# A change to a kernel

A Trainium2 kernel in raw Bass. Each change is traced through the code before it is run; then its result is given, and at the end why.

## The inputs

From the reference program:

~~~python
D_MODEL = 1024
BATCH = 1
SEQ = 512
DEPTH = 1
CHUNK = 64
Q_BLOCK = 128
HEAD_DIM = 64
N_HEADS_SPARSE = 8
N_HEADS_SB = 8
W_SPARSE = N_HEADS_SPARSE * HEAD_DIM
W_SB = N_HEADS_SB * HEAD_DIM
N_IDX_HEADS = 8
IDX_DIM = 64
INDEX_TOPK = 256
N_BUCKETS = 32
MAX_DISTANCE = 128
D_FF = -(-8 * D_MODEL // (3 * 256)) * 256
RMS_EPS = 1e-6
IN_SIZES = (W_SPARSE, W_SPARSE, W_SPARSE,
            N_IDX_HEADS * IDX_DIM, IDX_DIM, N_IDX_HEADS,
            W_SB, W_SB, W_SB,
            D_MODEL, D_MODEL)
IN_WIDTH = sum(IN_SIZES)
kernel_name = 'hybrid_dsa_stickbreaking_block'
_drawn_inputs = setup_inputs
def setup_inputs(seed: int = 0) -> dict:
    key = jax.random.key(seed)
    ks = jax.random.split(key, 16)
    f32 = jnp.float32
    def w(k, shape, fan_in):
        return jax.random.normal(k, shape, f32) * fan_in ** -0.5
    def gain(k):
        return 1.0 + 0.05 * jax.random.normal(k, (DEPTH, D_MODEL), f32)
    return {
        'x': jax.random.normal(ks[0], (BATCH, SEQ, D_MODEL), f32),
        'w_in': w(ks[1], (DEPTH, D_MODEL, IN_WIDTH), D_MODEL),
        'w_branch_sparse': w(ks[2], (DEPTH, W_SPARSE, D_MODEL), W_SPARSE),
        'w_branch_sb': w(ks[3], (DEPTH, W_SB, D_MODEL), W_SB),
        'w_out': w(ks[4], (DEPTH, D_MODEL, D_MODEL), D_MODEL),
        'w_gate_up': w(ks[5], (DEPTH, D_MODEL, 2 * D_FF), D_MODEL),
        'w_down': w(ks[6], (DEPTH, D_FF, D_MODEL), D_FF),
        'g_pre_mix': gain(ks[7]),
        'g_post_mix': gain(ks[8]),
        'g_pre_ffn': gain(ks[9]),
        'g_post_ffn': gain(ks[10]),
        'rel_bias': 0.5 * jax.random.normal(ks[11], (N_BUCKETS, N_HEADS_SPARSE), f32),
    }
def setup_inputs(seed=0):
    import zlib
    import numpy as np
    out = dict(_drawn_inputs(seed))
    spreads = {}
    factors = {}
    for name, (base, spread) in spreads.items():
        noise = np.random.default_rng([zlib.crc32(name.encode()), seed]).standard_normal(out[name].shape)
        drawn = base * np.exp(spread * noise) if base else spread * noise
        out[name] = __import__('jax').numpy.asarray(drawn.astype(out[name].dtype))
    for name, factor in factors.items():
        out[name] = (out[name] * factor).astype(out[name].dtype)
    return out
~~~

## The kernel

This version passes the check below. Parts that the changes do not touch are left out, as marked.

~~~python
import math
from contextlib import ExitStack
import numpy as np
import concourse.bass as bass
from concourse import mybir
F32 = mybir.dt.float32
F32R = mybir.dt.float32r
ACT = mybir.ActivationFunctionType
ALU = mybir.AluOpType
P = 128
D, S = 1024, 512
KC = D // P
TB = S // P
HD = 64
HEADS = 8
PAIRS = HEADS // 2
CHUNK = 64
TOPK = min(256, S // 4)
FF = -(-8 * D // (3 * 256)) * 256
FC = FF // P
EPS = 1e-6
BUCKETS, MAX_DISTANCE = 32, 128
W = HEADS * HD
COL_QA, COL_KA, COL_VA, COL_QI = 0, W, 2 * W, 3 * W
# ... lines 25 to 29 left out
KW = HD + HEADS
T_QI = 0
# ... lines 32 to 35 left out
T_MIX = T_GA + KC
T_OUT = T_MIX + 2 * KC
T_UP = T_OUT + KC
T_DOWN = T_UP + 2 * FC
T_END = T_DOWN + FC
PACK = {4: 0, 3: 512, 1: 896, 2: 1024}
# ... lines 42 to 48 stand in the diff
    exact = half // 2
    n = abs(rel)
    if n >= exact:
        ratio = np.float32(np.log(np.float32(n) / np.float32(exact))) / np.float32(math.log(MAX_DISTANCE / exact))
        n = min(half - 1, exact + int(ratio * np.float32(half - exact)))
    return (half if rel > 0 else 0) + n
def bias_runs():
    runs = []
    for e in range(383):
        b = t5_bucket(e - 255)
        if runs and runs[-1][0] == b:
            runs[-1][2] = e + 1
        else:
            runs.append([b, e, e + 1])
    runs[-1][2] = 384
    return runs
def build(nc, x, w_in, w_branch_sparse, w_branch_sb, w_out, w_gate_up, w_down,
          g_pre_mix, g_post_mix, g_pre_ffn, g_post_ffn, rel_bias, out):
    ctx = ExitStack()
    def sem(name):
        return ctx.enter_context(nc.semaphore(name))
    top = [0]
    def sb(name, cols, dt=F32, rows=P):
        shape = [rows] + (list(cols) if isinstance(cols, (list, tuple)) else [cols])
        t = nc.alloc_sbuf_tensor_at(name, shape, dt, offset=base + top[0])
        top[0] += -(-int(np.prod(shape[1:])) * 4 // 32) * 32
        return t
    base = -(-nc.sbuf_base // 32) * 32
    h_hi, h_lo = sb("h_hi", [KC, S], F32R), sb("h_lo", [KC, S], F32R)
    raw = sb("raw", [4, 1024])
    w_hi, w_lo = sb("w_hi", [2, 1024], F32R), sb("w_lo", [2, 1024], F32R)
    ident = sb("ident", P)
# ... lines 81 to 89 stand in the diff
    w_tok = sb("w_tok", [TB, HEADS])
    far = sb("far", HEADS)
    row_max, neg_max, p_sum, p_inv = (sb(n, [2, TB]) for n in ("row_max", "neg_max", "p_sum", "p_inv"))
    rel_t = sb("rel_t", BUCKETS, rows=HEADS)
    f_bias = sb("f_bias", 384, rows=HEADS)
    zeros8 = sb("zeros8", 384, rows=HEADS)
# ... lines 96 to 110 left out
    x_in = sb("x_in", [TB, D])
    qi_hi, qi_lo = sb("qi_hi", [PAIRS, S], F32R), sb("qi_lo", [PAIRS, S], F32R)
    ki_hi, ki_lo = sb("ki_hi", S, F32R), sb("ki_lo", S, F32R)
    wi_t = sb("wi_t", S)
    end = max(end, top[0])
    top[0] = zone1 + 4 * (16 * S + TB * 1024)
    kw_raw = sb("kw_raw", [KC, KW])
# ... lines 118 to 130 stand in the diff
    x1 = sb("x1", [TB, D])
    top[0] -= 4 * TB * D
    sig_a, sig_b = sb("sig_a", [2, S]), sb("sig_b", [2, S])
    top[0] += 4 * (TB * D - 4 * S)
    end = max(end, top[0])
    ps = ctx.enter_context(nc.psum_tensor("ps", [P, 8, 512], F32))
    flat = ps[:, :, :].rearrange("p b n -> p (b n)")
    def bank(b, cols=512):
        return ps[:, b, 0:cols]
    Z = [2 * 512, 5 * 512]
    def z(s, a, b):
        return flat[:, Z[s] + a:Z[s] + b]
# ... lines 143 to 149 stand in the diff
    raw_in, whi, wlo, tile_done = sem("raw_in"), sem("whi"), sem("wlo"), sem("tile_done")
    acc_free = sem("acc_free")
    sq, va, sd, rs = ([sem(f"{n}{k}") for k in range(4)] for n in ("sq", "va", "sd", "rs"))
    xn, tr_done, hhi, hlo = sem("xn"), sem("tr_done"), sem("hhi"), sem("hlo")
    const, const_gp, const_ve, tri_in = sem("const"), sem("const_gp"), sem("const_ve"), sem("tri_in")
    kwhi, kwlo, kw_done, kihi, kilo, ki_dup, wi_done, wtok = (
        sem(n) for n in ("kwhi", "kwlo", "kw_done", "kihi", "kilo", "ki_dup", "wi_done", "wtok"))
    qihi = sem("qihi")
    iz, irelu, iacc = sem("iz"), sem("irelu"), sem("iacc")
    tk_max, tk_rep, mask_done = sem("tk_max"), sem("tk_rep"), sem("mask_done")
    v_done, va_out, vb_out = sem("v_done"), sem("va_out"), sem("vb_out")
    passed = sem("passed")
    qkhi, qklo, vhi, vlo = sem("qkhi"), sem("qklo"), sem("vhi"), sem("vlo")
    zdone, soft, s_ok, ahi, alo, cdone, edone, odone, ohi, olo = (
        sem(n) for n in ("zdone", "soft", "s_ok", "ahi", "alo", "cdone", "edone", "odone", "ohi", "olo"))
    bmask, logits, negmax, pexp, pinv, pnorm, ptr, pthi, ptlo = (
        sem(n) for n in ("bmask", "logits", "negmax", "pexp", "pinv", "pnorm", "ptr", "pthi", "ptlo"))
    sig, gated, mixed, mhi, mlo = (sem(n) for n in ("sig", "gated", "mixed", "mhi", "mlo"))
    kdone, ynorm, x1_dve, x1_pool = sem("kdone"), sem("ynorm"), sem("x1_dve"), sem("x1_pool")
    summed, wsb_in, y_scaled = sem("summed"), sem("wsb_in"), sem("y_scaled")
    silu_done, act_done, dhi, dlo = sem("silu_done"), sem("act_done"), sem("dhi"), sem("dlo")
    x1_in, rows_in, y_done, stored = sem("x1_in"), sem("rows_in"), [sem("y_done0"), sem("y_done1")], sem("stored")
    out_rows = out[0].rearrange("(t p) d -> p t d", p=P)
    x_rows = x[0].rearrange("(t p) d -> p t d", p=P)
    win = w_in[0].rearrange("(c p) n -> p c n", p=P)
# ... lines 175 to 177 left out
    wo = w_out[0].rearrange("(c p) n -> p c n", p=P)
    wd = w_down[0].rearrange("(c p) n -> p c n", p=P)
    block = ctx.enter_context(nc.Block())
    def at(i, n=1):
# ... lines 182 to 191 stand in the diff
                sp.wait_ge(wlo, (d - 1) * 2)
            if not isinstance(d, int) or d >= 1:
                sp.wait_ge(raw_in, d * 32)
            if first:
                first(d, j)
            for u in range(2):
                dst, s = src(raw[:, at((d % 2) * 2 + u), :], j, u)
                sp.dma_start(dst, s).then_inc(raw_in, 16)
        def cols(w, first, step_j, step_u):
            def src(dst, j, u):
                return dst.rearrange("p o (c n) -> p (o c) n", c=KC), w[:, :, at(first + j * step_j + u * step_u, P)]
            return src
# ... lines 204 to 210 stand in the diff
        pair(1, 1, cols(win, COL_QI, 2 * P, P))
        loop(T_QKB, PAIRS, cols(win, COL_QB, P, W))
        sp.wait_ge(f_out, 1)
        sp.dma_start(f_dram, f_bias[:, :]).then_inc(f_out, 16)
        sp.wait_ge(f_out, 17)
        sp.dma_start(f_copies, f_dram.unsqueeze(1).to_broadcast([HEADS, P, 384])).then_inc(f_out, 16)
        def v_rows(dst, j, u):
            d2 = dst.rearrange("p o (s n) -> p (o s) n", s=2)
            rows = w_in[0][at((2 * j + u) * P, P), :]
# ... lines 220 to 223 left out
        sp.wait_ge(f_out, 33)
        pair(T_GA // 2, 0, cols(win, COL_GA, 2 * P, P))
        def toeplitz_rows(j):
            for h in range(2):
                sp.wait_ge(bmask, j * 2 + (h + 1))
# ... lines 229 to 238 left out
        def branch_sb(d, j):
            for u in range(2):
                d2 = raw[:, at((d % 2) * 2 + u), :].rearrange("p o (c n) -> p (o c) n", c=KC)
                sp.dma_start(d2[:, 4:8, :], wbr[1][:, :, at((2 * j + u) * P, P)]).then_inc(wsb_in, 16)
            sp.wait_ge(wsb_in, j * 32 + 32)
# ... lines 244 to 246 left out
        pair(T_OUT // 2 - 1, KC // 2 - 1, branch, branch_sb)
        def rows(w):
            def src(dst, j, u):
                return dst.rearrange("p o n -> p (o n)"), w[at((2 * j + u) * P, P), :]
            return src
        loop(T_OUT, KC // 2, rows(w_out[0]))
        sp.wait_ge(mlo, 2 + KC)
        for t in range(TB):
# ... lines 255 to 264 stand in the diff
    def _(pe):
        mm = nc.tensor.matmul
        def weights(t):
            pe.wait_ge(whi, t + 1)
            pe.wait_ge(wlo, t + 1)
        def chunk_mms(acc, slot, c, first, last, a_hi_, a_lo_):
            whi_c = w_hi[:, slot, c * P:(c + 1) * P]
            wlo_c = w_lo[:, slot, c * P:(c + 1) * P]
            mm(acc, whi_c, a_hi_, start=first, stop=False)
            mm(acc, whi_c, a_lo_, start=False, stop=False)
            return mm(acc, wlo_c, a_hi_, start=False, stop=last)
# ... lines 276 to 281 stand in the diff
            if not isinstance(e, int) or e >= 2:
                pe.wait_ge(acc_free, e - 1)
            proj_part(acc, slot, 0, KC).then_inc(tile_done, 1)
        def token_block(t, slot, act_hi_, act_lo_, first, last):
            for p, (a, w) in enumerate(((act_hi_, w_hi), (act_hi_, w_lo), (act_lo_, w_hi))):
                for n in range(2):
                    ins = mm(bank(2 * t + n), a[:, t * P:(t + 1) * P], w[:, slot, n * 512:(n + 1) * 512],
                             start=first and p == 0, stop=last and p == 2)
            return ins
        def token_tile(slot, act_hi_, act_lo_, first, last, order=range(TB), before=None, signal=None):
# ... lines 292 to 298 left out
        def last_tiles(end, acts):
            weights(end - 2)
            for i, (u, t) in enumerate(((0, 0), (0, 1), (0, 2), (1, 0), (1, 1), (1, 2), (0, 3), (1, 3))):
                if i == 3:
                    weights(end - 1)
                ins = token_block(t, u, *acts[u], False, u == 1)
                if t == TB - 1:
# ... lines 306 to 335 stand in the diff
            ins = mm(ps[:, 7, t * HEADS:(t + 1) * HEADS], wi_t[HD:KW, t * P:(t + 1) * P],
                     ident[HD:KW, HD:KW], start=True, stop=True)
        ins.then_inc(wi_done, 1)
        for h in range(HEADS):
            j, r, s = h // 2, HD * (h % 2), h % 2
            if s == 0:
                pe.wait_ge(acc_free, j + 1)
            if h == 0:
                pe.wait_ge(kilo, 1)
            if h == 1:
                pe.wait_ge(ki_dup, 1)
# ... lines 347 to 349 left out
            for b in (3, 2, 1):
                n = (b + 1) * P
                dst = z(s, PACK[b + 1], PACK[b + 1] + n)
                for p, (q, k) in enumerate(((qi_hi, ki_hi), (qi_hi, ki_lo), (qi_lo, ki_hi))):
                    ins = mm(dst, q[r:r + HD, j, b * P:(b + 1) * P], k[r:r + HD, 0:n],
                             start=p == 0, stop=p == 2)
            ins.then_inc(iz, 1)
# ... lines 357 to 367 stand in the diff
            r = HD * h
            if h == 0:
                pe.wait_ge(qkhi, 2 * j + 2)
                pe.wait_ge(qklo, 2 * j + 2)
# ... lines 372 to 381 left out
        def sb_sums(j, h):
            pe.wait_ge(alo, j * 4 + (2 * h + 1))
            for k in range(TB):
                a = PACK[TB - k]
                for k2 in range(k, TB):
                    n, a2 = (TB - k2) * P, PACK[TB - k2]
                    o = a + (k2 - k) * P
                    for part in (a_hi, a_lo):
                        ins = mm(z(h, o, o + n), (neg_tri if k2 == k else neg_ones)[:, :],
                                 part[:, h, a2:a2 + n], start=False, stop=True, skip_group_check=True)
            ins.then_inc(cdone, 1)
# ... lines 393 to 399 left out
        def pair_tiles(g):
            t, e = T_QKA + g * 2, 3 * PAIRS + g * 2
            def part(u, c0, c1):
                if c0 == 0:
                    weights(t + u)
                    pe.wait_ge(acc_free, e + (u - 1))
                ins = proj_part(bank(u), u, c0, c1)
                if c1 == KC:
                    ins.then_inc(tile_done, 1)
# ... lines 409 to 415 left out
        def sb_iteration(j):
            tile = pair_tiles(j + 1)
            sb_scores(j, 0)
            tile(0, 0, 4)
# ... lines 420 to 427 stand in the diff
            sb_sums(j, 1)
        tile, tile2 = pair_tiles(0), pair_tiles(1)
        pe.wait_ge(va_out, 1)
        tile(0, 0, 6)
# ... lines 432 to 445 left out
        def sp_scores(j, h):
            r = HD * h
            if h == 0:
                pe.wait_ge(qkhi, 2 * (PAIRS + j) + 2)
                pe.wait_ge(qklo, 2 * (PAIRS + j) + 2)
                pe.wait_ge(olo, HEADS + 1)
# ... lines 452 to 458 left out
        def sp_turn(j, h):
            pe.wait_ge(pnorm, 2 * j + h + 1)
            pe.wait_ge(olo, 2 * PAIRS + 2 * j + h + 2)
            for k in range(TB):
                for b in range(k, TB):
                    o, a = PACK[TB - k] + (b - k) * P, PACK[b + 1] + k * P
                    ins = nc.tensor.transpose(z(1, o, o + P), e_buf[:, h, a:a + P], ident[:, :])
            ins.then_inc(ptr, 1)
        def sp_attend(j, h):
            if h == 0:
                pe.wait_ge(vhi, j + (PAIRS + 1))
                pe.wait_ge(vlo, j + (PAIRS + 1))
            pe.wait_ge(ptlo, j * 2 + (h + 1))
# ... lines 472 to 488 stand in the diff
        sp_scores(0, 0)
        sp_iteration(0, True, False)
        with pe.Fori(1, PAIRS - 1) as j:
            sp_iteration(j, False, False)
# ... lines 493 to 497 left out
        def branch_pair(j, first):
            for u in range(2):
                weights(T_MIX + 4 * j + 2 + u)
                pe.wait_ge(mixed, 2 * j + u + 1)
                if first and u == 0:
# ... lines 503 to 505 left out
                    pe.wait_ge(olo, 2 + 2 * HEADS)
                    branch(j, u, 3, 4).then_inc(tile_done, 1)
                else:
                    branch(j, u, 0, 8).then_inc(tile_done, 1)
        def gates(j):
            for u in range(2):
                weights(T_MIX + 4 * j + u)
                pe.wait_ge(sig, 4 * j + (u - 1))
                proj_part(bank(u), u, 0, KC).then_inc(tile_done, 1)
# ... lines 515 to 523 left out
        for c in range(KC - 2):
            pe.wait_ge(mlo, 2 + c + 1)
            weights(T_OUT + c)
            token_tile(c % 2, m_hi[:, c, :], m_lo[:, c, :], c == 0, False,
                       order=(2, 0, 1, 3) if c == 0 else range(TB),
# ... lines 529 to 547 stand in the diff
            pe.wait_ge(dhi, c + 1)
            pe.wait_ge(dlo, c + 1)
        def down(c, u, first):
            ready(c)
            token_tile(u, d_hi[:, u, :], d_lo[:, u, :], first, False).then_inc(tile_done, 1)
# ... lines 553 to 557 left out
        pe.wait_ge(dhi, FC)
        pe.wait_ge(dlo, FC)
        last_tiles(T_END, [(d_hi[:, u, :], d_lo[:, u, :]) for u in range(2)])
    @block.scalar
    def _(sc):
        run = nc.scalar.activation
        def split(d, u):
            sc.wait_ge(raw_in, d * 32 + 32)
            if not isinstance(d, int) or d >= 1:
                sc.wait_ge(tile_done, d * 2 + (u - 1))
            run(w_hi[:, at(u), :], raw[:, at((d % 2) * 2 + u), :], ACT.Copy).then_inc(whi, 1)
        def read_out(t, u, slot, scale):
            sc.wait_ge(tile_done, t + 1)
            run(proj[:, at(slot), :], ps[:, at(u), :], ACT.Copy, scale=scale).then_inc(acc_free, 1)
        def split_qk(g):
            sc.wait_ge(acc_free, g * 2 + (PAIRS + 2))
            if not isinstance(g, int) or g >= 1:
                sc.wait_ge(zdone, g * 2)
            run(q_hi[:, :].unsqueeze(1), proj[:, at(g * 2), :], ACT.Copy).then_inc(qkhi, 1)
            run(k_hi[:, :].unsqueeze(1), proj[:, at(g * 2 + 1), :], ACT.Copy).then_inc(qkhi, 1)
        def split_v(g):
            sc.wait_ge(vb_out, TB)
            if not isinstance(g, int) or g >= 1:
                sc.wait_ge(odone, g * 2)
            run(v_hi[:, :, :], v_tok[:, :, at((g * P + W) % (2 * W), P)], ACT.Copy).then_inc(vhi, 1)
        def square(k, t, src, dst):
            run(dst, src, ACT.Square, accum_out=sumsq[:, k * TB + t:k * TB + t + 1]).then_inc(sq[k], 1)
        def root(k, t):
# ... lines 586 to 611 stand in the diff
        for h in range(HEADS):
            s = h % 2
            sc.wait_ge(iz, h + 1)
            if h >= 2:
                sc.wait_ge(iacc, h - 1)
            run(relu_buf[:, s, 0:PACK[1]], z(s, 0, PACK[1]), ACT.Relu, scale=HD ** -0.5)
            run(relu_buf[:, s, PACK[2]:TRI], z(s, PACK[2], TRI), ACT.Relu, scale=HD ** -0.5).then_inc(irelu, 1)
# ... lines 619 to 625 left out
        for t in range(TB):
            sc.wait_ge(*((v_done, t + 1) if t < TB - 1 else (tile_done, T_V + KC)))
            run(v_tok[:, t, 0:W], bank(2 * t), ACT.Copy).then_inc(va_out, 1)
# ... lines 629 to 634 left out
        def out_hi(i, chunk, h, b):
            r = HD * h
            sc.wait_ge(odone, i + 1)
            run(o_hi[r:r + HD, at(chunk), :], ps[r:r + HD, b:b + 1, :], ACT.Copy).then_inc(ohi, 1)
        def softplus_parts(j, h, steps):
            e = e_buf[:, h, :]
            for i in steps:
                if i == 0:
                    sc.wait_ge(zdone, j * 2 + (h + 1))
                    ins = run(e, z(h, 0, TRI), ACT.Abs)
                else:
                    sc.wait_ge(soft, j * 6 + (3 * h + i))
                    ins = run(e, e, ACT.Exp, scale=-1.0) if i == 1 else run(e, e, ACT.Ln, bias=1.0)
                ins.then_inc(soft, 1)
        def breaks(j, h):
            sc.wait_ge(cdone, j * 2 + (h + 1))
            run(e_buf[:, h, :], z(h, 0, TRI), ACT.Exp).then_inc(edone, 1)
# ... lines 652 to 674 left out
        def softmax(j, h):
            sc.wait_ge(negmax, j * 2 + (h + 1))
# ... lines 677 to 680 left out
        def turned_hi(j, h):
            sc.wait_ge(ptr, j * 2 + (h + 1))
            run(a_hi[:, h, :], z(1, 0, TRI), ACT.Copy).then_inc(pthi, 1)
# ... lines 684 to 713 left out
        def gates(j):
            for u in range(2):
                sc.wait_ge(mlo, j * 2 + (u + 1))
                run(sig_a[:, at(u), :], proj[:, at(j * 2 + u), :], ACT.Sigmoid,
                    scale=HD ** 0.5 if u == 0 else 1.0).then_inc(sig, 1)
            for u in range(2):
                sc.wait_ge(tile_done, j * 4 + (T_MIX + u + 1))
                run(sig_b[:, u, :], bank(u), ACT.Sigmoid).then_inc(sig, 1)
        sc.wait_ge(acc_free, 7 * PAIRS)
# ... lines 723 to 730 left out
        for c in range(KC - 2):
            split((T_OUT + c + 2) // 2, c % 2)
        def square_sum(k, t, end_tile, blocks):
            if t < TB - 1:
                sc.wait_ge(kdone, blocks + t + 1)
            else:
                sc.wait_ge(tile_done, end_tile)
# ... lines 738 to 756 stand in the diff
        def up(j):
            for u in range(2):
                split(j * 2 + (T_UP // 2 + u + 1), 0)
                sc.wait_ge(act_done, j * 2 + (u + 1))
                run(silu[:, u, :], bank(2 * u), ACT.Silu).then_inc(silu_done, 1)
                split(j * 2 + (T_UP // 2 + u + 1), 1)
        with sc.Fori(0, FC // 2 - 1) as j:
# ... lines 764 to 767 left out
        with sc.Fori(0, FC // 2 - 1) as j:
            for u in range(2):
                split(j + (T_DOWN // 2 + 1), u)
                round_act(j * 2 + (u + 2), u)
        nc.scalar.preload_act_table(ACT.Sqrt)
        for t in range(TB):
            square_sum(3, t, T_END, TB - 1)
# ... lines 775 to 780 stand in the diff
                                compare_op=ALU.not_equal, fill=1.0).then_inc(const, 1)
        nc.gpsimd.memset(zeros8[:, :], 0.0).then_inc(const_gp, 1)
        nc.gpsimd.memset(tri_f[:, :], -1.0).then_inc(const_gp, 1)
# ... lines 784 to 793 stand in the diff
        def split_qk(g):
            for i, (lo, hi) in enumerate(((q_lo, q_hi), (k_lo, k_hi))):
                gp.wait_ge(qkhi, g * 2 + (i + 1))
                nc.gpsimd.tensor_tensor(lo[:, :].unsqueeze(1), proj[:, at(g * 2 + i), :], hi[:, :].unsqueeze(1), sub).then_inc(qklo, 1)
        def split_v(g):
            gp.wait_ge(vhi, g + 1)
            nc.gpsimd.tensor_tensor(v_lo[:, :, :], v_tok[:, :, at((g * P + W) % (2 * W), P)], v_hi[:, :, :], sub).then_inc(vlo, 1)
        def bias_and_mask(j, h):
            gp.wait_ge(toep_in[h], j * 16 + 16)
            gp.wait_ge(logits, j * 2 + (h + 1))
            for b in (3, 2, 0, 1):
# ... lines 805 to 807 left out
                ins = nc.gpsimd.tensor_tensor(bias_mask[:, a + near:a + end_], score[:, a + near:a + end_],
                                              toeplitz[:, h, skip:2 * P], ALU.add)
                if near:
                    nc.gpsimd.tensor_tensor(bias_mask[:, a:a + near], score[:, a:a + near],
                                            far[:, at(j * 2 + h)].to_broadcast([P, near]), ALU.add)
            ins.then_inc(bmask, 1)
        gp.sem_inc(bmask, 2)
        split(0, 0)
# ... lines 816 to 821 stand in the diff
        split_qk(0)
        for c in range(KC):
            split((T_V + c + 2) // 2, c % 2)
        split_v(0)
        split(T_QKA // 2 + 1, 0)
        split(T_QKA // 2 + 1, 1)
# ... lines 828 to 835 left out
        gp.wait_ge(mask_done, 1)
# ... lines 837 to 845 left out
        with gp.Fori(0, PAIRS - 1) as j:
            sp_iteration(j, False)
        sp_iteration(PAIRS - 1, True)
        with gp.Fori(T_MIX // 2 + 2, T_UP // 2) as d:
            for u in range(2):
                split(d, u)
        def residual(k, t, done):
# ... lines 853 to 864 stand in the diff
        stt, tt, ts = nc.vector.scalar_tensor_tensor, nc.vector.tensor_tensor, nc.vector.tensor_scalar
        sub = ALU.subtract
        def variance(k, t):
            i = slice(k * TB + t, k * TB + t + 1)
            ve.wait_ge(sq[k], t + 1)
            ts(var[:, i], sumsq[:, i], 1.0 / D, EPS, ALU.mult, ALU.add).then_inc(va[k], 1)
# ... lines 871 to 893 stand in the diff
        nc.vector.tensor_copy(neg_tri[:, :], tri_f[:, :]).then_inc(const_ve, 1)
        nc.vector.memset(ones_f[:, :], -1.0).then_inc(const_ve, 1)
        ve.wait_ge(const, 1)
# ... lines 897 to 909 stand in the diff
        nc.vector.tensor_copy(w_tok[:, :, :].rearrange("p t h -> p (t h)"), ps[:, 7, 0:TB * HEADS]).then_inc(wtok, 1)
        ve.wait_ge(wtok, 1)
        for h in range(HEADS):
            ve.wait_ge(irelu, h + 1)
            for b in (3, 2, 1):
                a, n = PACK[b + 1], (b + 1) * P
                src, w = relu_buf[:, h % 2, a:a + n], w_tok[:, b, h:h + 1]
# ... lines 917 to 923 left out
        ve.wait_ge(iacc, HEADS)
# ... lines 925 to 927 left out
        with ve.Fori(0, TOPK // 8) as r:
            ve.wait_ge(tk_rep, r * 3 + 3)
            ve.sem_inc(passed, 1)
# ... lines 931 to 934 left out
            ve.sem_inc(passed, 1)
# ... lines 936 to 946 left out
        for t in range(TB):
            ve.wait_ge(*((v_done, t + 1) if t < TB - 1 else (tile_done, T_V + KC)))
            nc.vector.tensor_copy(v_tok[:, t, W:2 * W], bank(2 * t + 1)).then_inc(vb_out, 1)
        def split_e(n, h):
            nc.vector.tensor_copy(a_hi[:, h, :], e_buf[:, h, :]).then_inc(ahi, 1)
            ve.wait_ge(ahi, n + 1)
            tt(a_lo[:, h, :], e_buf[:, h, :], a_hi[:, h, :], sub).then_inc(alo, 1)
        def rest_out(n, chunk, h, b):
            r = HD * h
            ve.wait_ge(ohi, n + 1)
            tt(o_lo[r:r + HD, at(chunk), :], ps[r:r + HD, b:b + 1, :], o_hi[r:r + HD, at(chunk), :], sub).then_inc(olo, 1)
        def softplus(j, h, between=None):
            ve.wait_ge(soft, j * 6 + (3 * h + 3))
            stt(e_buf[:, h, :], z(h, 0, TRI), 0.0, e_buf[:, h, :], ALU.max, ALU.add).then_inc(s_ok, 1)
# ... lines 961 to 977 left out
        def logits_and_max(j, h):
            ve.wait_ge(zdone, j * 2 + (HEADS + h + 1))
            ve.wait_ge(bmask, j * 2 + (h + 3))
            ve.sem_inc(passed, 1)
# ... lines 982 to 987 left out
            ts(neg_max[:, h, :], row_max[:, h, :], -1.0, None, ALU.mult).then_inc(negmax, 1)
# ... lines 989 to 996 left out
        def turned_lo(j, h):
            ve.wait_ge(pthi, j * 2 + (h + 1))
            tt(a_lo[:, h, :], z(1, 0, TRI), a_hi[:, h, :], sub).then_inc(ptlo, 1)
# ... lines 1000 to 1019 left out
        with ve.Fori(0, KC // 2) as j:
            for u in range(2):
                ve.wait_ge(sig, j * 4 + (u + 3))
                ve.wait_ge(tile_done, j * 4 + (T_MIX + u + 3))
                tt(sig_a[:, u, :], sig_a[:, u, :], bank(4 * u + 2), ALU.mult).then_inc(gated, 1)
                tt(sig_b[:, u, :], sig_b[:, u, :], bank(4 * u + 3), ALU.mult).then_inc(mixed, 1)
                ve.wait_ge(gated, j * 2 + (u + 1))
                ve.wait_ge(mixed, j * 2 + (u + 3))
                tt(sig_a[:, u, :], sig_a[:, u, :], sig_b[:, u, :], ALU.add).then_inc(summed, 1)
                ve.wait_ge(summed, j * 2 + (u + 1))
                nc.vector.tensor_copy(m_hi[:, at(j * 2 + u), :], sig_a[:, at(u), :]).then_inc(mhi, 1)
                ve.wait_ge(mhi, j * 2 + (u + 1))
                tt(m_lo[:, at(j * 2 + u), :], sig_a[:, at(u), :], m_hi[:, at(j * 2 + u), :], sub).then_inc(mlo, 1)
        def scale_sum(k, norm, t, gain):
# ... lines 1034 to 1053 stand in the diff
                ve.wait_ge(tile_done, j * 4 + (T_UP + 2 * u + 2))
                tt(act[:, at(j * 2 + u), :], silu[:, at(u), :], ps[:, 2 * u + 1:2 * u + 2, :], ALU.mult).then_inc(act_done, 1)
        def rest_act(j):
            for u in range(2):
                ve.wait_ge(dhi, j * 2 + (u + 1))
                tt(d_lo[:, at(u), :], act[:, at(j * 2 + u), :], d_hi[:, at(u), :], sub).then_inc(dlo, 1)
        with ve.Fori(0, FC // 2 - 1) as j:
            up(j)
        rest_act(0)
        up(FC // 2 - 1)
        with ve.Fori(1, FC // 2) as j:
# ... lines 1065 to 1071 stand in the diff
def kernel(**inputs):
    import concourse.bacc as bacc
    from concourse.bass_utils import run_bass_kernel_spmd
    nc = bacc.Bacc("TRN2", target_bir_lowering=False, num_devices=1)
# ... lines 1076 to 1083 left out
~~~

## The check

Each version is built for the chip and then run in the instruction-level simulator with its race detector on. The run must end, and the outputs must be finite and agree with the reference within bounds. A version can fail by a data race, a semaphore race, a deadlock, NaN or inf, wrong values, a read of memory that it has not written, or a refusal by the build. The simulator fills memory that was never written with NaN and refuses most reads of bytes that still belong to an earlier tile.

## Change 1, to the kernel above

~~~diff
--- before.py
+++ after.py
@@ -42,7 +42,6 @@
 TRI = 1280
 REPLACED = -3.4e38
 OUTSIDE = -3.0e38
-FIRST_TURN = (2, 0, 1, 3, 4, 5, 6, 7)
 MASKED = -1.0e30
 def t5_bucket(rel):
     half = BUCKETS // 2
@@ -81,9 +80,6 @@
     big_ident = sb("big_ident", P, F32R)
     neg_tri = sb("neg_tri", P, F32R)
     neg_ones = sb("neg_ones", P, F32R)
-    g_cols = sb("g_cols", 2 * KC)
-    g_pre_col, g_ffn_col = g_cols[:, 0:KC], g_cols[:, KC:2 * KC]
-    gains = sb("gains", P, rows=2 * KC)
     rel_in_rows = sb("rel_in_rows", HEADS, rows=BUCKETS)
     sumsq, var, std, rstd = (sb(n, 4 * TB) for n in ("sumsq", "var", "std", "rstd"))
     max8 = sb("max8", [3, 8])
@@ -118,13 +114,14 @@
     kw_hi, kw_lo = sb("kw_hi", [KC, KW], F32R), sb("kw_lo", [KC, KW], F32R)
     relu_buf = sb("relu_buf", [2, TRI])
     x_square = sb("x_square", D)
+    g_in, one_row = sb("g_in", D, rows=1), sb("one_row", P, rows=1)
     tri_f, ones_f = sb("tri_f", P), sb("ones_f", P)
     top[0] = zone1
     act = sb("act", [FC, S])
     d_hi, d_lo = sb("d_hi", [2, S], F32R), sb("d_lo", [2, S], F32R)
     silu = sb("silu", [2, S])
     y_buf = sb("y_buf", [TB, D])
-    g_mix_row, g_out_row = sb("g_mix_row", D), sb("g_out_row", D)
+    g_mix_row, g_out_row, g_ffn_row = sb("g_mix_row", D), sb("g_out_row", D), sb("g_ffn_row", D)
     assert top[0] <= zone2
     top[0] = zone2
     m_hi, m_lo = sb("m_hi", [KC, S], F32R), sb("m_lo", [KC, S], F32R)
@@ -143,7 +140,7 @@
     f_dram = nc.dram_tensor("f_dram", (HEADS, 384), F32, kind="Internal").ap()
     f_copies = nc.dram_tensor("f_copies", (HEADS, P, 384), F32, kind="Internal").ap()
     x_in_got = [sem(f"x_in_got{t}") for t in range(TB)]
-    small_in = sem("small_in")
+    small_in, first_in = sem("small_in"), sem("first_in")
     kw_in, far_in, f_out = sem("kw_in"), sem("far_in"), sem("f_out")
     small_turned, small_kept = sem("small_turned"), sem("small_kept")
     toep_in = [sem("toep_in0"), sem("toep_in1")]
@@ -182,10 +179,9 @@
         return bass.ds(i, n)
     @block.sync
     def _(sp):
-        sp.dma_start(gains[0:KC, :], g_pre_mix[0].rearrange("(c p) -> c p", p=P)).then_inc(small_in, 16)
-        sp.dma_start(gains[KC:2 * KC, :], g_pre_ffn[0].rearrange("(c p) -> c p", p=P)).then_inc(small_in, 16)
         sp.dma_start(rel_in_rows[:, :], rel_bias).then_inc(small_in, 16)
-        for t in range(TB):
+        sp.dma_start(g_in[:, :], g_pre_mix).then_inc(small_in, 16)
+        for t in range(2):
             sp.dma_start(x_in[:, t, :], x_rows[:, t, :]).then_inc(x_in_got[t], 16)
         def pair(d, j, src, first=None):
             if not isinstance(d, int) or d >= 2:
@@ -204,7 +200,12 @@
         def loop(first_tile, n, src):
             with sp.Fori(0, n) as j:
                 pair(j + first_tile // 2, j, src)
-        pair(0, 0, cols(win, COL_QI, 2 * P, P))
+        first_pair = cols(win, COL_QI, 0, P)
+        sp.dma_start(*first_pair(raw[:, 0:1, :], 0, 0)).then_inc(first_in, 16)
+        for t in range(2, TB):
+            sp.dma_start(x_in[:, t, :], x_rows[:, t, :]).then_inc(x_in_got[t], 16)
+        sp.sem_inc(raw_in, 16)
+        sp.dma_start(*first_pair(raw[:, 1:2, :], 0, 1)).then_inc(raw_in, 16)
         sp.dma_start(kw_raw[:, :, :], win[:, :, COL_KI:COL_KI + KW]).then_inc(kw_in, 16)
         far_bucket = t5_bucket(-MAX_DISTANCE - 1)
         sp.dma_start(far[:, :], rel_bias[far_bucket:far_bucket + 1, :].partition_broadcast(P)).then_inc(far_in, 16)
@@ -255,10 +256,11 @@
             sp.dma_start(x1[:, t, :], x_rows[:, t, :]).then_inc(x1_in, 16)
         sp.dma_start(g_mix_row[:, :], g_post_mix[0:1, :].partition_broadcast(P)).then_inc(rows_in, 16)
         sp.dma_start(g_out_row[:, :], g_post_ffn[0:1, :].partition_broadcast(P)).then_inc(rows_in, 16)
+        sp.dma_start(g_ffn_row[:, :], g_pre_ffn[0:1, :].partition_broadcast(P)).then_inc(rows_in, 16)
         loop(T_UP, FC, cols(wup, 0, P, FF))
         loop(T_DOWN, FC // 2, rows(w_down[0]))
         for t in range(TB):
-            sp.wait_ge(*((y_done[0], t + 1) if t < TB - 1 else (y_done[1], 1)))
+            sp.wait_ge(y_done[t % 2], t // 2 + 1)
             sp.dma_start(out_rows[:, t, :], x1[:, t, :]).then_inc(stored, 16)
         sp.wait_ge(stored, 16 * TB)
     @block.tensor
@@ -276,6 +278,11 @@
         def proj_part(acc, slot, c0, c1):
             for c in range(c0, c1):
                 ins = chunk_mms(acc, slot, c, c == 0, c == KC - 1, h_hi[:, c, :], h_lo[:, c, :])
+            return ins
+        def proj_blocks(slot, t0, t1):
+            for c in range(KC):
+                ins = chunk_mms(bank(slot)[:, t0 * P:t1 * P], slot, c, c == 0, c == KC - 1,
+                                h_hi[:, c, t0 * P:t1 * P], h_lo[:, c, t0 * P:t1 * P])
             return ins
         def proj_tile(t, e, slot, acc):
             weights(t)
@@ -306,30 +313,42 @@
                     ins.then_inc(tile_done, 1)
                 elif u == 1:
                     ins.then_inc(kdone, 1)
-        def turn(k, src, order):
-            for t in range(TB):
-                pe.wait_ge(xn, k * TB + t + 1)
-                for c in order:
-                    ins = nc.tensor.transpose(ps[:, c, t * P:(t + 1) * P], src[:, t, c * P:(c + 1) * P], ident[:, :])
-                    if t == TB - 1:
-                        ins.then_inc(tr_done, 1)
-        pe.wait_ge(const, 1)
-        pe.wait_ge(small_in, 48)
-        mm(ps[:, 7, 0:2 * KC], gains[:, :], ident[0:2 * KC, 0:2 * KC], start=True, stop=True)
-        mm(ps[0:HEADS, 7, 2 * KC:2 * KC + BUCKETS], rel_in_rows[:, :], ident[0:BUCKETS, 0:BUCKETS],
+        def turn(k, t, src):
+            pe.wait_ge(xn, k * TB + t + 1)
+            for c in range(KC):
+                ins = nc.tensor.transpose(bank(2 * t + c // 4)[:, c % 4 * P:(c % 4 + 1) * P],
+                                          src[:, t, c * P:(c + 1) * P], ident[:, :])
+            ins.then_inc(tr_done, 1)
+        def first_tiles(k, t, src, parts):
+            turn(k, 0, src)
+            turn(k, 1, src)
+            for i, (t0, t1) in enumerate(parts):
+                for u in range(2):
+                    if i == 0:
+                        weights(t + u)
+                    pe.wait_ge(hlo, k * TB + t1)
+                    ins = proj_blocks(u, t0, t1)
+                    if i == 0:
+                        turn(k, 2 + u, src)
+                    if t1 == TB:
+                        ins.then_inc(tile_done, 1)
+        pe.wait_ge(const, 2)
+        pe.wait_ge(small_in, 32)
+        for n in range(2):
+            mm(bank(6 + n), one_row[:, :], g_in[:, n * 512:(n + 1) * 512], start=True, stop=True)
+        mm(ps[0:HEADS, 5, 0:BUCKETS], rel_in_rows[:, :], ident[0:BUCKETS, 0:BUCKETS],
            start=True, stop=True).then_inc(small_turned, 1)
-        pe.wait_ge(small_kept, 2)
-        turn(0, x_in, FIRST_TURN)
+        pe.wait_ge(small_kept, 1)
+        first_tiles(0, T_QI, x_in, ((0, 2), (2, 4)))
         pe.wait_ge(kwhi, 1)
         pe.wait_ge(kwlo, 1)
-        for i, c in enumerate(FIRST_TURN):
-            pe.wait_ge(hlo, i + 1)
+        for c in range(KC):
             acc = ps[0:KW, 2, :]
-            mm(acc, kw_hi[:, c, :], h_hi[:, c, :], start=i == 0, stop=False)
+            mm(acc, kw_hi[:, c, :], h_hi[:, c, :], start=c == 0, stop=False)
             mm(acc, kw_hi[:, c, :], h_lo[:, c, :], start=False, stop=False)
-            ins = mm(acc, kw_lo[:, c, :], h_hi[:, c, :], start=False, stop=i == KC - 1)
+            ins = mm(acc, kw_lo[:, c, :], h_hi[:, c, :], start=False, stop=c == KC - 1)
         ins.then_inc(kw_done, 1)
-        for t in range(PAIRS):
+        for t in range(2, PAIRS):
             proj_tile(T_QI + t, t, t % 2, bank(t % 2))
         pe.wait_ge(kihi, 2)
         for t in range(TB):
@@ -357,11 +376,14 @@
         with pe.Fori(0, PAIRS) as j:
             for u in range(2):
                 proj_tile(T_QKB + 2 * j + u, PAIRS + 2 * j + u, u, bank(u))
-        pe.wait_ge(acc_free, PAIRS + 2 * PAIRS)
+        def v_banks(i):
+            if i == TB - 1:
+                pe.wait_ge(acc_free, PAIRS + 2 * PAIRS)
         pe.wait_ge(irelu, HEADS)
         for c in range(KC):
             weights(T_V + c)
             ins = token_tile(c % 2, h_hi[:, c, :], h_lo[:, c, :], c == 0, c == KC - 1,
+                             order=(1, 2, 3, 0) if c == 0 else range(TB), before=v_banks if c == 0 else None,
                              signal=v_done if c == KC - 1 else None)
             ins.then_inc(tile_done, 1)
         def sb_scores(j, h):
@@ -420,8 +442,8 @@
             sb_attend(j - 1, 1)
             tile(0, 4, 7)
             sb_scores(j, 1)
+            sb_sums(j, 0)
             tile(0, 7, 8)
-            sb_sums(j, 0)
             tile(1, 0, 6)
             sb_attend(j, 0)
             tile(1, 6, 8)
@@ -472,17 +494,17 @@
             attend(1, h)
         def sp_iteration(j, first, last):
             tile = pair_tiles(j + (PAIRS + 1))
-            tile(0, 0, 4)
+            tile(0, 0, 5)
             if first:
                 sb_attend(PAIRS - 1, 1)
             else:
                 sp_attend(j - 1, 1)
-            tile(0, 4, 8)
+            tile(0, 5, 8)
             sp_scores(j, 1)
             sp_turn(j, 0)
-            tile(1, 0, 4)
+            tile(1, 0, 5)
             sp_attend(j, 0)
-            tile(1, 4, 8)
+            tile(1, 5, 8)
             if not last:
                 sp_scores(j + 1, 0)
             sp_turn(j, 1)
@@ -529,19 +551,17 @@
                        before=out_banks if c == 0 else None).then_inc(tile_done, 1)
         pe.wait_ge(mlo, 2 + KC)
         last_tiles(T_OUT + KC, [(m_hi[:, c, :], m_lo[:, c, :]) for c in (KC - 2, KC - 1)])
-        pe.wait_ge(ynorm, TB)
-        turn(1, y_buf, range(KC))
-        with pe.Fori(0, FC // 2) as j:
-            for u in range(2):
+        first_tiles(1, T_UP, y_buf, ((0, 2), (2, 3), (3, 4)))
+        def up(j, us):
+            for u in us:
                 for g in range(2):
                     weights(T_UP + 4 * j + 2 * u + g)
                     if g == 0:
                         pe.wait_ge(act_done, 2 * j + u + 1)
-                    for c in range(KC):
-                        if u == 0 and g == 0:
-                            pe.wait_ge(hlo, KC + c + 1)
-                        ins = proj_part(bank(2 * u + g), g, c, c + 1)
-                    ins.then_inc(tile_done, 1)
+                    proj_part(bank(2 * u + g), g, 0, KC).then_inc(tile_done, 1)
+        up(0, (1,))
+        with pe.Fori(1, FC // 2) as j:
+            up(j, (0, 1))
         pe.wait_ge(act_done, 2 + FC)
         def ready(c):
             weights(c + T_DOWN)
@@ -586,26 +606,36 @@
             i = slice(k * TB + t, k * TB + t + 1)
             sc.wait_ge(va[k], t + 1)
             run(std[:, i], var[:, i], ACT.Sqrt).then_inc(sd[k], 1)
-        def round_turned(k, gain, order):
-            for i, c in enumerate(order):
-                sc.wait_ge(tr_done, k * KC + i + 1)
-                run(h_hi[:, c, :], bank(c), ACT.Copy, scale=gain[:, c:c + 1]).then_inc(hhi, 1)
-        for t in range(TB):
+        def block_banks(t):
+            return flat[:, 2 * t * 512:(2 * t + 2) * 512].rearrange("p (c n) -> p c n", n=P)
+        def round_turned(k, t):
+            sc.wait_ge(tr_done, k * TB + t + 1)
+            run(h_hi[:, :, t * P:(t + 1) * P], block_banks(t), ACT.Copy).then_inc(hhi, 1)
+        def square_x(t):
             sc.wait_ge(x_in_got[t], 16)
             if t:
                 sc.wait_ge(sq[0], t)
             square(0, t, x_in[:, t, :], x_square[:, :])
             root(0, t)
-        split(0, 0)
+        nc.scalar.preload_act_table(ACT.Sqrt)
+        square_x(0)
+        square_x(1)
+        sc.wait_ge(first_in, 16)
+        run(w_hi[:, 0, :], raw[:, 0, :], ACT.Copy).then_inc(whi, 1)
+        square_x(2)
+        round_turned(0, 0)
+        square_x(3)
+        round_turned(0, 1)
         split(0, 1)
+        round_turned(0, 2)
+        round_turned(0, 3)
         sc.wait_ge(kw_in, 16)
         run(kw_hi[:, :, :], kw_raw[:, :, :], ACT.Copy).then_inc(kwhi, 1)
-        sc.wait_ge(small_kept, 2)
-        round_turned(0, g_pre_col, FIRST_TURN)
-        sc.wait_ge(kw_done, 1)
-        run(ki_hi[0:HD, :], ps[0:HD, 2, :], ACT.Copy).then_inc(kihi, 1)
-        run(wi_t[HD:KW, :], ps[HD:KW, 2, :], ACT.Copy, scale=float(HEADS) ** -0.5).then_inc(kihi, 1)
         for t in range(PAIRS):
+            if t == 2:
+                sc.wait_ge(kw_done, 1)
+                run(ki_hi[0:HD, :], ps[0:HD, 2, :], ACT.Copy).then_inc(kihi, 1)
+                run(wi_t[HD:KW, :], ps[HD:KW, 2, :], ACT.Copy, scale=float(HEADS) ** -0.5).then_inc(kihi, 1)
             split((t + 2) // 2, t % 2)
             sc.wait_ge(tile_done, t + 1)
             run(qi_hi[:, t, :], bank(t % 2), ACT.Copy).then_inc(qihi, 1)
@@ -738,19 +768,26 @@
             square(k, t, ps[:, 2 * t:2 * t + 2, :].rearrange("p b n -> p (b n)"), y_buf[:, t, :])
             root(k, t)
         def square_x1(t):
-            sc.wait_ge(x1_dve if t == TB - 1 else x1_pool, 1 if t == TB - 1 else t + 1)
+            sc.wait_ge((x1_pool, x1_dve)[t % 2], t // 2 + 1)
             square(2, t, x1[:, t, :], y_buf[:, t, :])
+        nc.scalar.preload_act_table(ACT.Sqrt)
+        for t in range(TB):
+            if t == TB - 1:
+                split(T_UP // 2, 0)
+            square_sum(1, t, T_OUT + KC, 0)
+        for t in range(2):
+            square_x1(t)
             root(2, t)
-        nc.scalar.preload_act_table(ACT.Sqrt)
-        square_sum(1, 0, T_OUT + KC, 0)
-        for t in range(1, TB):
-            square_sum(1, t, T_OUT + KC, 0)
-            square_x1(t - 1)
-        square_x1(TB - 1)
+        split(T_UP // 2, 1)
+        square_x1(2)
+        round_turned(1, 0)
+        round_turned(1, 1)
+        root(2, 2)
+        square_x1(3)
+        root(2, 3)
         nc.scalar.preload_act_table(ACT.Silu)
-        split(T_UP // 2, 0)
-        split(T_UP // 2, 1)
-        round_turned(1, g_ffn_col, range(KC))
+        round_turned(1, 2)
+        round_turned(1, 3)
         def round_act(c, u):
             sc.wait_ge(act_done, c + 3)
             run(d_hi[:, at(u), :], act[:, at(c), :], ACT.Copy).then_inc(dhi, 1)
@@ -775,6 +812,7 @@
     @block.gpsimd
     def _(gp):
         sub = ALU.subtract
+        nc.gpsimd.memset(one_row[:, :], 1.0).then_inc(const, 1)
         nc.gpsimd.memset(ident[:, :], 0.0).then_inc(const_gp, 1)
         gp.wait_ge(const_gp, 1)
         nc.gpsimd.affine_select(ident[:, :], ident[:, :], pattern=[[-1, P]], base=0, channel_multiplier=1,
@@ -784,10 +822,6 @@
         gp.wait_ge(const_gp, 3)
         nc.gpsimd.affine_select(tri_f[:, :], tri_f[:, :], pattern=[[-1, P]], base=0, channel_multiplier=1,
                                 compare_op=ALU.is_ge, fill=0.0).then_inc(tri_in, 1)
-        gp.wait_ge(small_kept, 2)
-        for b, first, last in bias_runs():
-            ins = nc.gpsimd.tensor_scalar(f_bias[:, first:last], zeros8[:, first:last], rel_t[:, b:b + 1], None, ALU.add)
-        ins.then_inc(f_out, 1)
         def split(d, u):
             gp.wait_ge(whi, d * 2 + (u + 1))
             nc.gpsimd.tensor_tensor(w_lo[:, at(u), :], raw[:, at((d % 2) * 2 + u), :], w_hi[:, at(u), :], sub).then_inc(wlo, 1)
@@ -816,6 +850,10 @@
         split(0, 1)
         for t in range(PAIRS):
             split((t + 2) // 2, t % 2)
+        gp.wait_ge(small_kept, 1)
+        for b, first, last in bias_runs():
+            ins = nc.gpsimd.tensor_scalar(f_bias[:, first:last], zeros8[:, first:last], rel_t[:, b:b + 1], None, ALU.add)
+        ins.then_inc(f_out, 1)
         with gp.Fori(T_QKB // 2 + 1, T_V // 2 + 1) as d:
             for u in range(2):
                 split(d, u)
@@ -853,12 +891,12 @@
             gp.wait_ge(ynorm, k * TB + t + 1)
             nc.gpsimd.tensor_tensor(x1[:, t, :], x1[:, t, :], y_buf[:, t, :], ALU.add).then_inc(done, 1)
         gp.wait_ge(x1_in, 16 * TB)
-        for t in range(TB - 1):
+        for t in (0, 2):
             residual(0, t, x1_pool)
         with gp.Fori(T_UP // 2, T_END // 2) as d:
             for u in range(2):
                 split(d, u)
-        for t in range(TB - 1):
+        for t in (0, 2):
             residual(1, t, y_done[0])
     @block.vector
     def _(ve):
@@ -871,23 +909,26 @@
             ve.wait_ge(sd[k], t + 1)
             nc.vector.reciprocal(rstd[:, i], std[:, i]).then_inc(rs[k], 1)
             ve.wait_ge(rs[k], t + 1)
-        def scale_rows(k, t, dst, src, done):
+        def scale_rows(k, t, dst, src, gain):
             variance(k, t)
-            ts(dst, src, rstd[:, k * TB + t:k * TB + t + 1], None, ALU.mult).then_inc(done, 1)
-        def rest_turned(k, gain, order):
-            for i, c in enumerate(order):
-                ve.wait_ge(hhi, k * KC + i + 1)
-                stt(h_lo[:, c, :], bank(c), gain[:, c:c + 1], h_hi[:, c, :], ALU.mult, sub).then_inc(hlo, 1)
+            stt(dst, src, rstd[:, k * TB + t:k * TB + t + 1], gain, ALU.mult, ALU.mult).then_inc(xn, 1)
+        def rest_turned(k, t):
+            ve.wait_ge(hhi, k * TB + t + 1)
+            tt(h_lo[:, :, t * P:(t + 1) * P], flat[:, 2 * t * 512:(2 * t + 2) * 512].rearrange("p (c n) -> p c n", n=P),
+               h_hi[:, :, t * P:(t + 1) * P], sub).then_inc(hlo, 1)
         ve.sem_inc(olo, 2)
         ve.sem_inc(logits, 1)
         ve.sem_inc(mixed, 2)
         ve.sem_inc(mlo, 2)
         ve.sem_inc(act_done, 2)
         ve.wait_ge(small_turned, 1)
-        nc.vector.tensor_copy(g_cols[:, :], ps[:, 7, 0:2 * KC]).then_inc(small_kept, 1)
-        nc.vector.tensor_copy(rel_t[:, :], ps[0:HEADS, 7, 2 * KC:2 * KC + BUCKETS]).then_inc(small_kept, 1)
+        nc.vector.tensor_copy(rel_t[:, :], ps[0:HEADS, 5, 0:BUCKETS]).then_inc(small_kept, 1)
         for t in range(TB):
-            scale_rows(0, t, x_in[:, t, :], x_in[:, t, :], xn)
+            scale_rows(0, t, x_in[:, t, :], x_in[:, t, :], flat[:, 6 * 512:8 * 512])
+            if t >= 2:
+                rest_turned(0, t - 2)
+        rest_turned(0, TB - 2)
+        rest_turned(0, TB - 1)
         ve.wait_ge(kwhi, 1)
         tt(kw_lo[:, :, :], kw_raw[:, :, :], kw_hi[:, :, :], sub).then_inc(kwlo, 1)
         ve.wait_ge(tri_in, 1)
@@ -897,13 +938,13 @@
         ts(big_ident[:, :], ident[:, :], -MASKED, None, ALU.mult).then_inc(const_ve, 1)
         ve.wait_ge(const_ve, 2)
         nc.vector.tensor_copy(neg_ones[:, :], ones_f[:, :]).then_inc(const_ve, 1)
-        rest_turned(0, g_pre_col, FIRST_TURN)
-        ve.wait_ge(kihi, 2)
-        tt(ki_lo[0:HD, :], ps[0:HD, 2, :], ki_hi[0:HD, :], sub).then_inc(kilo, 1)
-        ve.wait_ge(kilo, 1)
-        nc.vector.tensor_copy(ki_hi[HD:P, :], ki_hi[0:HD, :])
-        nc.vector.tensor_copy(ki_lo[HD:P, :], ki_lo[0:HD, :]).then_inc(ki_dup, 1)
         for t in range(PAIRS):
+            if t == 2:
+                ve.wait_ge(kihi, 2)
+                tt(ki_lo[0:HD, :], ps[0:HD, 2, :], ki_hi[0:HD, :], sub).then_inc(kilo, 1)
+                ve.wait_ge(kilo, 1)
+                nc.vector.tensor_copy(ki_hi[HD:P, :], ki_hi[0:HD, :])
+                nc.vector.tensor_copy(ki_lo[HD:P, :], ki_lo[0:HD, :]).then_inc(ki_dup, 1)
             ve.wait_ge(qihi, t + 1)
             tt(qi_lo[:, t, :], bank(t % 2), qi_hi[:, t, :], sub).then_inc(acc_free, 1)
         ve.wait_ge(wi_done, 1)
@@ -1034,20 +1075,26 @@
             variance(norm, t)
             stt(y_buf[:, t, :], ps[:, 2 * t:2 * t + 2, :].rearrange("p b n -> p (b n)"),
                 rstd[:, norm * TB + t:norm * TB + t + 1], gain[:, :], ALU.mult, ALU.mult).then_inc(ynorm, 1)
-        def residual(k, done):
-            t = TB - 1
+        def residual(k, t, done):
             ve.wait_ge(ynorm, k * TB + t + 1)
             tt(x1[:, t, :], x1[:, t, :], y_buf[:, t, :], ALU.add).then_inc(done, 1)
         ve.wait_ge(x1_in, 16 * TB)
-        ve.wait_ge(rows_in, 32)
-        scale_sum(0, 1, 0, g_mix_row)
-        for t in range(1, TB):
+        ve.wait_ge(rows_in, 48)
+        for t in range(3):
             scale_sum(0, 1, t, g_mix_row)
-            if t == TB - 1:
-                residual(0, x1_dve)
-            scale_rows(2, t - 1, y_buf[:, t - 1, :], x1[:, t - 1, :], xn)
-        scale_rows(2, TB - 1, y_buf[:, TB - 1, :], x1[:, TB - 1, :], xn)
-        rest_turned(1, g_ffn_col, range(KC))
+        residual(0, 1, x1_dve)
+        def norm_x1(t):
+            scale_rows(2, t, y_buf[:, t, :], x1[:, t, :], g_ffn_row[:, :])
+        scale_sum(0, 1, 3, g_mix_row)
+        norm_x1(0)
+        norm_x1(1)
+        rest_turned(1, 0)
+        residual(0, 3, x1_dve)
+        rest_turned(1, 1)
+        norm_x1(2)
+        norm_x1(3)
+        rest_turned(1, 2)
+        rest_turned(1, 3)
         def up(j):
             for u in range(2):
                 ve.wait_ge(silu_done, j * 2 + (u + 1))
@@ -1065,7 +1112,8 @@
             rest_act(j)
         for t in range(TB):
             scale_sum(1, 3, t, g_out_row)
-        residual(1, y_done[1])
+            if t % 2:
+                residual(1, t, y_done[1])
     ctx.close()
 _INS = ["x", "w_in", "w_branch_sparse", "w_branch_sb", "w_out", "w_gate_up", "w_down",
         "g_pre_mix", "g_post_mix", "g_pre_ffn", "g_post_ffn", "rel_bias"]
~~~

### Trace

**Step 1. The hunks, in order.**
- Constants and buffers: `FIRST_TURN`, `g_cols` and `gains` go. `g_in` and `one_row` (one row each) and `g_ffn_row` arrive, and so does semaphore `first_in`.
- SP: `g_in` is loaded whole. The first weight pair is split between `first_in` and `raw_in`, with a `sem_inc(raw_in, 16)`. `g_ffn_row` brings `rows_in` to 48. Stores wait on `y_done[t % 2]`.
- PE: `proj_blocks`, `turn` per token block (banks 2t, 2t+1) and `first_tiles`. Gains are broadcast into banks 6 and 7, `rel_t` goes through bank 5. V order is (1,2,3,0) for `c == 0`. `sb_sums` and tile cut points shift.
- ACT: `round_turned` per block, with squares, splits and roots reordered.
- Pool: `one_row` memset on `const`, `bias_runs` moved later, residuals for t = 0 and 2.
- DVE: `scale_rows` takes a gain, `rest_turned` works per block, residuals for t = 1 and 3.

**Step 2. First weight pair.** Can `raw_in` 32 be met without tile 1? The contributions are SP's own 16 and the 16 of `raw[:, 1:2, :]`, so 32 needs the DMA. Tile 0 is read on ACT after `sc.wait_ge(first_in, 16)`, and Pool's `split(0, 0)` waits `whi` 1, which follows that read. Closed by the `first_in` wait.

**Step 3. `const`.** Pool increments it after `one_row` and after the `affine_select`, so 2 means both. PE waits 2. DVE still has `ve.wait_ge(const, 1)` before reading `ident` for `big_ident`; could it run after only the memset? DVE has already passed `ve.wait_ge(small_turned, 1)`, which PE raises after `pe.wait_ge(const, 2)`. The read is ordered through PE.

**Step 4. Early PSUM.** Gains occupy banks 6 and 7, written by `mm(bank(6 + n), one_row[:, :], g_in...)`, contraction 1, each 512 columns. The `rel_t` product occupies bank 5. The single increment on the third matmul covers all three, since matmuls complete in program order. Turn 2 writes banks 4 and 5: `pe.wait_ge(small_kept, 1)` guards bank 5. Turn 3 overwrites banks 6 and 7 after `xn` 4, when DVE has finished its last gain read. No collision there.

**Step 5. `first_tiles(0, ...)`.** Turns 0 and 1 fill banks 0–3. With part (0,2), u = 0 waits `hlo` 2, then writes bank 0 columns 0–255; then turn 2; u = 1 writes bank 1; then turn 3. Part (2,4) waits `hlo` 4. Its `start` clears bits for all of bank 0, but columns 0–255 are already complete and get no more accumulation, and bits are cleared, not data. `tile_done` reaches 2. Good.

**Step 6. Cycle among ACT, PE and DVE at the start.** ACT: squares 0 and 1, tile 0 split, square 2, `round_turned(0, 0)` at `tr_done` 1, square 3, `round_turned(0, 1)`, `split(0, 1)`. DVE: scale 0, 1, 2, `rest_turned` 0, scale 3, `rest_turned` 1. Scale 3 needs `sq[0]` 4, available once ACT has `tr_done` 1, which needs only `xn` 1. PE's `weights(1)` needs `whi` 2, which ACT reaches after `tr_done` 2. No cycle.

**Step 7. The new operand of `scale_rows`.** The line is `ts(dst, src, rstd[:, k * TB + t:k * TB + t + 1], gain, ALU.mult, ALU.mult)`. The binding is `stt, tt, ts = nc.vector.scalar_tensor_tensor, nc.vector.tensor_tensor, nc.vector.tensor_scalar`, so `ts` is `tensor_scalar`. What is `gain` in that position? The existing `ts(var[:, i], sumsq[:, i], 1.0 / D, EPS, ALU.mult, ALU.add)` shows that the fourth argument is the second scalar. Call one passes `flat[:, 6 * 512:8 * 512]`, shape [128, 1024]; call two passes `g_ffn_row[:, :]`, also [128, 1024]. Neither is [128, 1].

The Trainium skill's VectorE page says a scalar operand is an immediate or a [P, 1] operand read per partition. A tensor of 1024 columns is no such operand. Its PSUM location is not the objection, since one tensor input in PSUM would be allowed. `scale_sum` multiplies by a full row correctly because it uses `stt`, whose fourth argument is a tensor stream.

Two outcomes: the builder rejects a scalar of 1024 elements per partition, or it encodes only the start address and every column is multiplied by gain 0. The latter gives finite but wrong values, as gains are 1 + 0.05·normal and an RMS-normed row would carry a wrong gain per column. The two [P, 1] scalars would share fp32, so dtype raises nothing. The shape breaks the operand rule and is met when DVE's first `scale_rows` is built.

**Step 8. Later prefix: KI and V.** The kw product into bank 2 follows `hlo` 4, after turn 1's banks were read. `ki_lo` is read from bank 2 after `kihi` 2, and QI tiles 2 and 3 use banks 0 and 1. For V, blocks 1, 2, 3 use banks 2–7 after `irelu` 8; bank 0 is held by `v_banks` at position 3. How `before` is called stands in left-out lines.

**Step 9. Second norm.** DVE does scale_sum 0–2, residual 1, scale_sum 3, norms 0 and 1, `rest_turned(1, 0)`. ACT's `root(2, 0)` waits `va[2]` 1 from `norm_x1(0)`, after `scale_sum` 3; ACT has finished all four `square_sum` by then. `root(2, 2)` follows `round_turned(1, 1)`, and DVE's `norm_x1(2)` follows `rest_turned(1, 1)`, whose `hhi` 6 comes first. The early `split(T_UP // 2, 0)` waits `tile_done` T_UP − 1, raised by block (0,3) of `last_tiles`, before the final one. No cycle.

**Step 10. Bank reuse in up and residual ends.** Turn t overwrites banks 2t, 2t+1 after `xn` 4+t+1, which follows `scale_sum` t. `up(0, (1,))` uses banks 2 and 3, whose turned block was read before `hlo` 6. `square_x1(t)` waits `(x1_pool, x1_dve)[t % 2]` at 1, 1, 2, 2, matching Pool (0, 2) and DVE (1, 3). The stores' `y_done[t % 2]` counts match likewise.

**Step 11. Remaining.** `bias_runs` raises `f_out` after Pool's QI splits; SP waits for it after the QKB loads, whose first `wlo` counts do not depend on it beyond Pool's own order. `rows_in` 48 equals three loads. `zone2` stands in unprinted lines, so no space sum can be formed.

**Step 12. Weighing.** The synchronisation closes everywhere it can be checked. The certain fault is the [128, 1024] `gain` given to `tensor_scalar` as a scalar. It would come first as a build refusal over operand shape; the next likeliest is a wrong value, if the builder takes the first column only. The forecast is a refused build.

Verdict before the run: the build refuses it (chance of passing: 6 in 100).

### Result

The version passed the check.

## Why change 1 passed

A near version deadlocked:

~~~text
DeadlockException: Deadlock detected!
simulate(): machine quiescent with 66 timeline(s) still parked — deadlock:
  core 0 I-3047: parked on SemWait { wait: SyncWait { sync_type: semaphore, id: 123, ant_name: Some("va0"), wait_mode: sem_ge_imm, wait_value: Some(3), wait_reg: None }, receive_overhead_ns: 8 }
  core 0 I-3971: parked on SemWait { wait: SyncWait { sync_type: semaphore, id: 115, ant_name: Some("whi"), wait_mode: sem_ge_imm, wait_value: Some(2), wait_reg: None }, receive_overhead_ns: 35 }
[cut]
~~~

From that version to this one:

~~~diff
--- before.py
+++ after.py
@@ -143,5 +143,5 @@
     small_in, first_in = sem("small_in"), sem("first_in")
     kw_in, far_in, f_out = sem("kw_in"), sem("far_in"), sem("f_out")
-    small_turned, small_kept, gain_spread = sem("small_turned"), sem("small_kept"), sem("gain_spread")
+    small_turned, small_kept = sem("small_turned"), sem("small_kept")
     toep_in = [sem("toep_in0"), sem("toep_in1")]
     raw_in, whi, wlo, tile_done = sem("raw_in"), sem("whi"), sem("wlo"), sem("tile_done")
@@ -771,5 +771,4 @@
             sc.wait_ge((x1_pool, x1_dve)[t % 2], t // 2 + 1)
             square(2, t, x1[:, t, :], y_buf[:, t, :])
-            root(2, t)
         nc.scalar.preload_act_table(ACT.Sqrt)
         for t in range(TB):
@@ -777,11 +776,14 @@
                 split(T_UP // 2, 0)
             square_sum(1, t, T_OUT + KC, 0)
-        square_x1(0)
-        square_x1(1)
+        for t in range(2):
+            square_x1(t)
+            root(2, t)
         split(T_UP // 2, 1)
+        square_x1(2)
         round_turned(1, 0)
-        square_x1(2)
         round_turned(1, 1)
+        root(2, 2)
         square_x1(3)
+        root(2, 3)
         nc.scalar.preload_act_table(ACT.Silu)
         round_turned(1, 2)
@@ -924,6 +926,7 @@
         for t in range(TB):
             scale_rows(0, t, x_in[:, t, :], x_in[:, t, :], flat[:, 6 * 512:8 * 512])
-            if t:
-                rest_turned(0, t - 1)
+            if t >= 2:
+                rest_turned(0, t - 2)
+        rest_turned(0, TB - 2)
         rest_turned(0, TB - 1)
         ve.wait_ge(kwhi, 1)
@@ -1083,10 +1086,10 @@
         def norm_x1(t):
             scale_rows(2, t, y_buf[:, t, :], x1[:, t, :], g_ffn_row[:, :])
+        scale_sum(0, 1, 3, g_mix_row)
         norm_x1(0)
         norm_x1(1)
-        scale_sum(0, 1, 3, g_mix_row)
         rest_turned(1, 0)
+        residual(0, 3, x1_dve)
         rest_turned(1, 1)
-        residual(0, 3, x1_dve)
         norm_x1(2)
         norm_x1(3)
~~~

The place that broke in the near version is the start, where ACT and DVE each wait on the other. On ACT, `square_x(2)` ends in `root(0, 2)`, which waits `va[0]` 3, and `round_turned(0, 0)` stands behind it. On DVE, `variance(0, 2)` supplies that 3, and `rest_turned(0, 0)` waits `hhi` 1 from `round_turned(0, 0)`.

The near version ran `rest_turned(0, t - 1)` at t = 1, ahead of `scale_rows(0, 2, ...)`. ACT then parks on `va0` 3, as the message prints, and DVE, by its printed order, on `hhi` 1 (its line in the message is cut). `whi` 2 is never raised because ACT never reaches `split(0, 1)`.

Here `if t >= 2:` with `rest_turned(0, t - 2)` puts `va[0]` 3 before the first `hhi` wait. At the next step `root(0, 3)` needs `va[0]` 4, which follows `rest_turned(0, 0)`, whose `hhi` 1 ACT raised before `square_x(3)`.

By the printed order the second norm of the near version had two more such cycles, not reached. In one, `root(1, 3)` inside `square_sum` waited `va[1]` 4 ahead of `square_x1(0)`, while `scale_sum(0, 1, 3, g_mix_row)`, which raises it, followed `norm_x1(0)` and its wait for `sq[2]` 1. In the other, `square_x1(2)` held `root(2, 2)` ahead of `round_turned(1, 1)`, while `norm_x1(2)` followed `rest_turned(1, 1)`. Now `scale_sum(0, 1, 3, g_mix_row)` precedes `norm_x1(0)`, and `root(2, 2)` follows `round_turned(1, 1)`. The rule, from the code: a wait ahead of an increment on one in-order queue must not depend on that increment through the other queue.

The trace in hindsight. Step 7 went wrong. It read the line as `ts(dst, src, rstd[...], gain, ALU.mult, ALU.mult)`, where the diff has `stt`, and from "a scalar operand is an immediate or a [P, 1] operand" it concluded that the call must be refused or use only the first column. The run shows that the builder accepts the [128, 1024] `gain` as the tensor stream of `stt`, as in `scale_sum`, and that the values agree with the reference. The only scalar of this call is `rstd[...]`, a [P, 1] operand, so the run does not show the page to be wrong, and the call was not run on a chip.

The printed code never showed a refusal: no printed line checks that operand's width. What it did show was `stt`, to which both calls pass a whole gain row, 1024 columns like `src`; the step misread the name of the call.

Step 6 reached the right conclusion but listed "square 2" and "square 3" without the `root` inside `square_x`, so the `va[0]` 3 and 4 waits that decide the order were never counted. Step 9 did count the matching waits of the second norm. The trace's only named fault is not in the passing version as run.

To carry over. When two in-order engines interleave a statistics chain with a later stage, expand each helper and check that every wait inside it is supplied before the other engine waits on an increment that stands behind that wait on this one. Do not call a builder refusal certain before the name of the call has been read again off the printed line.
